# A change to a kernel

A Trainium2 kernel in raw Bass. Each change is traced through the code before it is run; then its result is given, and at the end why.

## The inputs

From the reference program:

~~~python
D_MODEL = 1024
BATCH = 1
SEQ = 256
DEPTH = 1
HEAD_DIM = 64
DILATED_GROUPS = ((128, 1), (512, 4), (2048, 16))
N_DIL = len(DILATED_GROUPS)
HEADS_PER_GROUP = 8
N_ATTN_HEADS = N_DIL * HEADS_PER_GROUP
ATTN_WIDTH = N_ATTN_HEADS * HEAD_DIM
ATTN_OUT_WIDTH = HEADS_PER_GROUP * HEAD_DIM
ATTN_BLOCK = 128
N_REL_BUCKETS = 32
REL_MAX_DISTANCE = 2048
D_INNER = 2 * D_MODEL
SSM_HEAD_DIM = 64
N_SSM_HEADS = D_INNER // SSM_HEAD_DIM
N_SSM_GROUPS = 4
HEADS_PER_SSM_GROUP = N_SSM_HEADS // N_SSM_GROUPS
D_STATE = 128
CONV_WIDTH = 4
SSD_CHUNK = 128
XBC_WIDTH = D_INNER + 2 * N_SSM_GROUPS * D_STATE
N_BRANCHES = 2
D_FF = -(-8 * D_MODEL // (3 * 256)) * 256
IN_PROJ_WIDTH = 3 * ATTN_WIDTH + D_INNER + XBC_WIDTH + N_SSM_HEADS + N_BRANCHES * D_MODEL
EPS = 1e-6
DEPTH_2 = 4
GRID_W = 64
CTX_LEN = 256
N_MIXERS = 3
D_FF_2 = 4 * D_MODEL
GLA_HEADS = 4
GLA_KEY_DIM = D_MODEL // 2
GLA_VAL_DIM = D_MODEL
GLA_DK = GLA_KEY_DIM // GLA_HEADS
GLA_DV = GLA_VAL_DIM // GLA_HEADS
def setup_inputs(seed=0):
    out = dict(first_inputs(seed))
    for name, value in second_inputs(seed + 1).items():
        if name != "x":
            out[name + "_2"] = value
    return out
def setup_inputs(seed=0):
    import zlib
    import numpy as np
    out = dict(_drawn_inputs(seed))
    spreads = {}
    factors = {'norm1_w': 2.782,
     'conv_b': 3.427,
     'ssm_norm_w': 4.72,
     'norm2_w': 3.795,
     'g_norm_mix_2': 5.091,
     'g_norm_mlp_2': 3.401,
     'gla_b_g_2': 4.261,
     'gla_g_head_2': 8.0,
     'conv_b_pw1_2': 43.289,
     'conv_b_dw_2': 37.326,
     'conv_ln_g_2': 43.538,
     'conv_ln_b_2': 178.795,
     'conv_b_pw2_2': 64.0,
     'attn_g_q_2': 28.379,
     'attn_g_k_2': 25.991,
     'd_skip': 2.9}
    for name, (base, spread) in spreads.items():
        noise = np.random.default_rng([zlib.crc32(name.encode()), seed]).standard_normal(out[name].shape)
        drawn = base * np.exp(spread * noise) if base else spread * noise
        out[name] = __import__('jax').numpy.asarray(drawn.astype(out[name].dtype))
    for name, factor in factors.items():
        out[name] = (out[name] * factor).astype(out[name].dtype)
    return out
~~~

## The kernel

This version passes the check below. Parts that the changes do not touch are left out, as marked.

~~~python
from contextlib import ExitStack
import numpy as np
import concourse.bass as bass
from concourse import mybir
F32 = mybir.dt.float32
F32R = mybir.dt.float32r
ALU = mybir.AluOpType
ACT = mybir.ActivationFunctionType
AX = mybir.AxisListType
P = 128
D = 1024
KC = D // P
S = 256
T2 = 2 * S
# ... lines 15 to 17 left out
RAW = 4
# ... lines 19 to 21 left out
HD = 64
GROUP_HEADS = 8
# ... lines 24 to 39 left out
GH = 4
DV = 256
GCH = 64
# ... lines 43 to 45 left out
QH = 16
MODC = 6 * KC
def layout(items):
    at, n = {}, 0
    for name, w in items:
        at[name] = (n, w)
        n += w
    return at, n
VEC, NVEC = layout([
# ... lines 55 to 59 left out
CST, NCST = layout([("ident", P), ("ones", P), ("tri", P), ("blocks", P), ("causal", GCH), ("anticausal", GCH),
                    ("restart", T2), ("strips", 2)])
def constants():
# ... lines 63 to 95 left out
    rope = np.zeros((P, P + 2 * S), np.float32)
# ... lines 97 to 106 left out
class Role:
    def __init__(self, eng, sems):
        self.eng, self.sems, self.n = eng, sems, {}
    def value(self, key):
        return self.n.get(key, 0)
    def next(self, name, k=1, key=None):
        key = key or "w " + name
        self.n[key] = self.n.get(key, 0) + k
        return self.sems[name], self.value(key)
    def made(self, name, k=1):
        self.n["m " + name] = self.n.get("m " + name, 0) + k
        return self.sems[name], k
    def answered(self, made, taken):
        return self.sems[taken], self.value("m " + made)
    def own(self, name):
        return self.sems[name], self.value("m " + name)
SEMS = (["raw_loaded%d" % i for i in range(RAW)] + [
    "params_loaded", "x_loaded", "rel_table", "rel_stored", "rel_loaded0", "rel_loaded1", "wg2_loaded",
    "rope_loaded", "result_ready", "stored",
    "cond_ready", "mod_ready", "mod_taken", "mod_rows", "mod_rows_taken", "hi_ready", "lo_ready", "chunk_ready", "chunk_taken", "part_ready", "part_hi", "part_lo",
    "dve_step", "act_step", "norm_input", "square_ready", "square_summed", "sum_ready", "stat_read", "rstd_ready",
    "gate_ready", "rel_rows", "cin_ready", "conv_ready",
    "scores_ready", "logits_taken", "neg_max", "exp_ready", "recip_ready", "probs_ready", "turned_ready",
    "turned_taken", "values_ready",
    "dt_abs", "dt_log", "dta_ready", "sums_ready", "xs_turned", "xs_taken", "b_turned", "b_taken",
    "toend_in", "toend_exp", "toend_ready", "state_ready", "state_taken", "cb_ready", "cb_taken",
    "spread_ready", "gap_ready", "decay_ready", "spread_exp", "mix_ready", "y_ready", "y_taken",
# ... lines 134 to 140 stand in the diff
        u.extend((what, k) for k in range(n))
    run("q", 6)
    run("k", 6)
    run("v", 6)
    run("attn_branch", 4)
    run("xbc", 12)
    run("dt", 1)
    run("z", 8)
    run("ssm", 8)
    run("gates", 8)
    run("out", 4)
    for p, n in enumerate((8, 8, 6)):
        run(("ffn_in", p), n)
        run(("ffn_out", p), 4)
    for i in range(LAYERS):
        if i % 3 == 0:
            run(("gla_g1", i // 3), 1)
            run(("gla_qk", i // 3), 4)
            run(("gla_v", i // 3), 4)
            run(("gla_r", i // 3), 4)
            run(("gla_out", i // 3), 4)
        elif i % 3 == 1:
# ... lines 163 to 170 stand in the diff
            run((("mlp_out", i), p), 4)
    ring = []
    for n, block in enumerate(u):
# ... lines 174 to 188 left out
    if what in ("q", "k", "v"):
# ... lines 190 to 200 left out
def places(ring):
    split = [p for p, (what, k) in enumerate(ring) if not is_mod(what)]
    plain = [p for p, (what, k) in enumerate(ring) if is_mod(what)]
    at = {}
    for n, p in enumerate(split):
        what, k = ring[p]
# ... lines 207 to 211 left out
def place(nc, ctx):
    b = Buffers()
    def sb(stack, name, shape, dt=F32):
        return stack.enter_context(nc.sbuf_tensor(name, shape, dt))
    b.vec = sb(ctx, "vec", [P, NVEC])
    b.cst = sb(ctx, "cst", [P, NCST])
# ... lines 218 to 221 left out
    b.part = [sb(ctx, f"part{i}", [P, T2]) for i in range(4)]
# ... lines 223 to 227 left out
    b.sg = [sb(ctx, f"sg{i}", [P, T2]) for i in range(2)]
    b.small = sb(ctx, "small", [P, 64])
# ... lines 230 to 258 left out
    b.xn = [sb(ctx, f"xn{n}", [P, KC, T2], F32R) for n in ("hi", "lo")]
    with ExitStack() as st:
        b.hid = [sb(st, f"hid{n}", [P, KC, T2], F32R) for n in ("hi", "lo")]
    with ExitStack() as st:
# ... lines 263 to 269 left out
        b.ends, b.att = two("ends", [P, 8]), two("att", [P, 4, GCH])
        b.qb0 = [sb(st, f"qb{i}", [P, T2]) for i in range(2)]
        b.kdt0 = [sb(st, f"kdt{i}", [P, 4, P]) for i in range(2)]
        b.gs2 = [[b.sg[i][:, j * DV:(j + 1) * DV] for j in range(2)] for i in range(2)]
# ... lines 274 to 277 left out
        b.tap = [sb(st, f"tap{i}", [P, T2]) for i in range(4)]
        b.taps = sb(st, "taps", [P, T2])
    with ExitStack() as st:
# ... lines 281 to 288 stand in the diff
    return b.gqk[:, h, :] if d else b.qb0[h % 2][:]
def turned_keys(b, h, d):
    return b.gqk[:, GH + h, :].rearrange("p (a t) -> p a t", t=P) if d else b.kdt0[h % 2][:]
def decay_buffers(b, h, d):
# ... lines 293 to 298 stand in the diff
    sp.dma_start(b.x[:], dram["x"]).then_inc(R.sems["x_loaded"], 16)
    sp.dma_start(b.rel[:], dram["rel"]).then_inc(R.sems["params_loaded"], 16)
    sp.dma_start(b.relb[:], dram["relb"]).then_inc(R.sems["params_loaded"], 16)
    wall, ring = dram["wall"], dram["ring"]
    split, plain, at = places(ring)
    for pos in range(len(ring)):
        if pos >= RAW:
            before = pos - RAW
            if is_mod(ring[before][0]):
                sp.wait_ge(R.sems["mod_rows"], plain.index(before) + 1)
            else:
                sp.wait_ge(R.sems["lo_ready"], split.index(before) + 1)
# ... lines 311 to 315 left out
def products(nc, b, R, pe, ring):
    mm = nc.tensor.matmul
    g = {"chunks": 0, "unit": 0, "norms": 0, "mods": 0}
    split, plain, at = places(ring)
    bank = b.bank
    cst = lambda name: b.cst[:, CST[name][0]:CST[name][0] + CST[name][1]]
    ident, ones, tri = cst("ident"), cst("ones"), cst("tri")
    def three(out, w, x, first, last):
        (wh, wl), (xh, xl) = w, x
        mm(out, wh, xh, start=first, stop=False)
        mm(out, wh, xl, start=False, stop=False)
        return mm(out, wl, xh, start=False, stop=last)
    def unit(x, t, kc=KC, k0=0, tokens_out=False, fresh=False, single=False):
        s = g["unit"] % SPL
        pe.wait_ge(*R.next("lo_ready"))
        for c in range(1 if single else 2):
# ... lines 332 to 335 left out
            if not tokens_out:
                for k in range(kc):
                    if fresh and c == 0:
                        pe.wait_ge(*R.next("part_lo"))
                    last = three(out[:, 0:t], [w[s][:, k, c * P:(c + 1) * P] for w in (b.whi, b.wlo)],
                                 [h[:, k0 + k, 0:t] for h in x], k == 0, k == kc - 1)
            else:
                tiles = t // P // 2
# ... lines 344 to 356 left out
            pe.wait_ge(R.sems["chunk_taken"], g["chunks"] - 1)
# ... lines 358 to 389 left out
    def stage(n, x, t, fresh=False, beside=None, **kw):
        for k in range(n):
            what, number = ring[split[g["unit"]]]
            unit(x, t, fresh=fresh and k == 0, **kw)
            if beside:
                beside(k)
            mod = mod_beside(what, number)
            if mod:
                mods(mod[0], 1, bank[5], 2 * GAPM if mod[0] else 0)
                if mod[1] == MODU - 1:
                    mod_sums(MODU * (mod[0] + 1) - 1, mod[0], bank[5], 0)
# ... lines 401 to 408 left out
        last = mm(bank[5 + gr][0:GROUP_HEADS, 0:384], b.relb[:, gr * GROUP_HEADS:(gr + 1) * GROUP_HEADS],
                  b.rel[:, 0:384], start=True, stop=True)
    last.then_inc(*R.made("rel_rows"))
    norm_sum(S)
    stage(6, b.xn1, S, fresh=True)
    stage(6, b.xn1, S)
    stage(6, b.xn1, S, tokens_out=True)
    pe.wait_ge(R.sems["chunk_taken"], 2 * at["attn_branch"])
    steps = [(h, qt) for h in range(GROUP_HEADS) for qt in range(2)]
    def scores(n):
        h, qt = steps[n]
        nk = P * (qt + 1)
        base = HD * (h % 2)
        if n >= 2:
            pe.wait_ge(*R.next("logits_taken"))
        for gr in range(NG):
            c = gr * 4 + h // 2
            out = bank[4][:, gr * P:(gr + 1) * P] if qt == 0 else \
                bank[6 + gr // 2][:, (gr % 2) * S:(gr % 2) * S + nk]
            last = mm(out, b.qk[base:base + HD, c, qt * P:(qt + 1) * P],
                      b.qk[base:base + HD, 12 + c, 0:nk], start=True, stop=True)
        last.then_inc(*R.made("scores_ready"))
    before = R.n["w part_lo"]
    def values(n):
        h, qt = steps[n]
        kt = qt + 1
        if n >= 8 and n % 4 == 0:
            pe.wait_ge(R.sems["part_lo"], before + h // 2 - 1)
        base = HD * (h % 2)
        for i in range(NG * kt):
            col = (i // kt) * GROUP_HEADS * HD + h * HD
            last = mm(bank[2 + (h // 2) % 2][base:base + HD, qt * P:(qt + 1) * P],
                      b.v[:, i % kt, col:col + HD], b.turned[n % 2][:, i, :], start=(i == 0),
                      stop=(i == NG * kt - 1))
        last.then_inc(*R.made("values_ready"))
    scores(0)
    for n, (h, qt) in enumerate(steps):
        if n + 1 < len(steps):
            scores(n + 1)
        kt = qt + 1
# ... lines 449 to 459 left out
    stage(4, b.ao, S, kc=4, fresh=True)
    stage(12, b.xn1, S)
    stage(1, b.xn1, S, tokens_out=True)
# ... lines 463 to 465 left out
                pe.wait_ge(R.sems["chunk_taken"], 2 * at["z"])
# ... lines 467 to 475 left out
        last = mm(bank[6][:, ct * 64 + 32:ct * 64 + 64], ones, b.dt[:, 2, ct, :], start=True, stop=True)
    last.then_inc(*R.made("sums_ready"))
    for gr in range(SSM_G):
        last = nc.tensor.transpose(bank[7][:, gr * P:(gr + 1) * P], b.xbc[:, 16 + gr, 0:P], ident)
# ... lines 480 to 526 left out
        norm_sum(S, n=4)
    stage(4, b.big, S, fresh=True)
    stage(4, b.big, S, k0=KC, fresh=True)
    stage(8, b.xn1, S)
    stage(4, b.big, S, fresh=True)
    norm_sum(S)
    for p, n in enumerate((8, 8, 6)):
        stage(n, b.xn1, S, fresh=(p == 0))
        stage(4, b.big, S, kc=n, fresh=True)
    norm_sum(S)
    def gla(i, t):
# ... lines 538 to 560 left out
        def turn(h, c, tiles, out):
            for tt in tiles:
                last = nc.tensor.transpose(out[:, tt * P:(tt + 1) * P], b.go[:, tt, c * P:(c + 1) * P], ident)
            last.then_inc(*R.made("ot_ready"))
# ... lines 565 to 571 left out
        stage(1, b.xn, T2, fresh=True, single=True)
        pe.wait_ge(R.sems["chunk_taken"], 2 * at[("gla_qk", i // 3)])
        stage(4, b.xn, T2, beside=first_gates)
        stage(4, b.xn, T2, tokens_out=True, beside=first_weights)
        for _ in slow_unit(b.xn, t):
            pass
        pe.wait_ge(R.sems["chunk_taken"], 2 * at[("gla_r", i // 3)])
        CHUNK = ((4, 5, 6, 7, 0, 1, 2, 3), (7, 6, 5, 4, 3, 2, 1, 0))
        for h in range(GH):
            ahead = h + 1 < GH
            beside = slow_unit(b.xn, t) if ahead else iter(())
# ... lines 583 to 629 left out
            for _ in beside:
# ... lines 631 to 633 left out
        for c in range(2):
            turn(GH - 1, c, range(2), (turn_bank, gate_bank)[c])
        pe.wait_ge(*R.next("ot_taken", 2))
        pe.wait_ge(R.sems["chunk_taken"], 2 * at[("gla_out", i // 3)])
        stage(4, b.xn, t, fresh=True)
    def conv():
        stage(8, b.xn, T2, fresh=True)
        pe.wait_ge(*R.next("mean_summed", KC - 1))
        mm(bank[5][:, :], ones, b.nmean[:], start=True, stop=True).then_inc(*R.made("mean_ready"))
# ... lines 643 to 700 stand in the diff
            norm_sum(t)
            return
        mods(i + 1, 2, bank[5], m)
# ... lines 704 to 719 left out
def splits_and_functions(nc, b, R, act, ring):
    fn = nc.scalar.activation
    g = {"unit": 0, "taken": 0, "part": 0}
    blocks, plain, at = places(ring)
    bank = b.bank
# ... lines 725 to 734 left out
    def part(dst, src=None, width=None, by_chunk=None):
        if by_chunk is None:
            act.wait_ge(*R.next("part_ready"))
        else:
            act.wait_ge(R.sems["chunk_taken"], by_chunk)
        src = b.part[g["part"] % 4][:, 0:width] if src is None else src
        nc.scalar.copy(dst, src).then_inc(*R.made("part_hi"))
        g["part"] += 1
    def chunk():
        act.wait_ge(*R.next("chunk_ready", 1, "evac"))
    def room():
        act.wait_ge(R.sems["chunk_taken"], R.value("evac") + (-2))
    def stage(n, body=None, last=False):
        for k in range(n):
            if not (last and k == n - 1):
                split()
            if body is None:
                R.n["evac"] = R.n.get("evac", 0) + 2
            else:
                body(k)
            g["taken"] += 1
    def bank_of(c):
        return bank[2 * (g["taken"] % SPL) + c]
    def square(c, src, t):
        if c == 2 or c >= 4:
            act.wait_ge(*R.next("square_summed"))
        fn(b.part[c % 2][:, 0:t], src, ACT.Square).then_inc(*R.made("square_ready"))
    def squares(src, t, n=KC):
        act.wait_ge(*R.next("norm_input"))
        act.wait_ge(R.sems["part_lo"], R.value("m part_hi"))
# ... lines 765 to 770 left out
                act.wait_ge(R.sems["chunk_taken"], R.value("evac"))
# ... lines 772 to 785 left out
    act.wait_ge(R.sems["dve_step"], 1)
# ... lines 787 to 794 left out
    def exponent(n):
        act.wait_ge(*R.next("neg_max"))
        nk = P * (n % 2 + 1)
        fn(b.logits[n % 2][:, :, 0:nk], b.logits[n % 2][:, :, 0:nk], ACT.Exp, bias=b.small[:, 20 + n % 2:21 + n % 2],
           accum_out=b.small[:, 24 + n % 2:25 + n % 2]).then_inc(*R.made("exp_ready"))
    for n in range(2 * GROUP_HEADS):
        exponent(n)
        act.wait_ge(*R.next("recip_ready"))
        nk = P * (n % 2 + 1)
        fn(b.logits[n % 2][:, :, 0:nk], b.logits[n % 2][:, :, 0:nk], ACT.Copy,
           scale=b.small[:, 28 + n % 2:29 + n % 2]).then_inc(*R.made("probs_ready"))
# ... lines 806 to 822 left out
    fn(ab, ab, ACT.Exp, scale=-1.0).then_inc(*R.made("act_step"))
    act.wait_ge(*R.own("act_step"))
    fn(ab, ab, ACT.Ln, bias=1.0).then_inc(*R.made("dt_log"))
# ... lines 826 to 874 left out
    def gla(i, t):
# ... lines 876 to 895 left out
        def output_norm(h, half):
            act.wait_ge(*R.next("o_ready"))
            at = 4 * h + 2 * half
            for tt in range(2):
                fn(b.modrow[:], bank[6 + half][:, tt * DV:(tt + 1) * DV], ACT.Square,
                   accum_out=b.small[:, at + tt:at + tt + 1]).then_inc(*R.made("act_step"))
# ... lines 902 to 910 left out
        def gated_parts(c, n, waits):
            for fc in range(c, c + n):
                act.wait_ge(*R.next("ot_taken", waits if fc == c else 1))
                nc.scalar.copy(b.xn[0][:, fc, 0:t], b.silu[:, fc, 0:t]).then_inc(*R.made("part_hi"))
# ... lines 915 to 958 left out
    def conv():
        def glu(k):
# ... lines 961 to 964 left out
            fn(b.sg[0][:], bank_of(1)[:], ACT.Sigmoid, bias=b.vec[:, bg:bg + 1]).then_inc(*R.made("gate_ready"))
            act.wait_ge(R.sems["chunk_taken"], R.value("evac") - 1)
            for j in range(TAPS_BESIDE):
# ... lines 968 to 971 left out
                fn(b.tap[(k * TAPS_BESIDE + j) % 4][:].rearrange("p (s t) -> p s t", s=2),
                   b.u[:, k, :, tap:tap + S], ACT.Copy, scale=b.vec[:, w:w + 1]).then_inc(*R.made("tap_product"))
        stage(8, glu)
        act.wait_ge(*R.next("mean_ready"))
        fn(b.nmean[:], bank[5][:], ACT.Copy, scale=1.0 / D).then_inc(*R.made("mean_taken"))
        squares(lambda c: b.dw[:, c, :], T2)
        rstd(T2, D)
        for c in range(KC):
            act.wait_ge(*R.next("ln_ready"))
            fn(b.sg[c % 2][:], b.dw[:, c, :], ACT.Sigmoid).then_inc(*R.made("gate_ready"))
# ... lines 982 to 1017 stand in the diff
        if i == 0:
            norm(T2)
        else:
            rstd(T2, D)
# ... lines 1022 to 1028 left out
        rstd(t, D)
        operand_parts(t)
        def hidden(k):
            for c in range(2):
                chunk()
                room()
                fn(b.sg[c][:, 0:t], bank_of(c)[:, 0:t], ACT.Relu).then_inc(*R.made("gate_ready"))
# ... lines 1036 to 1041 left out
def halves_and_mixes(nc, b, R, pool, ring, dram):
    tt = nc.gpsimd.tensor_tensor
    g = {"part": 0}
    split, plain, at = places(ring)
    def part(hi, lo, src=None, width=None):
        pool.wait_ge(*R.next("part_hi"))
        src = b.part[g["part"] % 4][:, 0:width] if src is None else src
        tt(lo, src, hi, ALU.subtract).then_inc(*R.made("part_lo"))
        g["part"] += 1
    def sum_squares(t, n=KC):
        total = b.part[2][:, 0:t]
        for c in range(1, n):
            pool.wait_ge(*R.next("square_ready", 2 if c == 1 else 1))
            if c > 1:
                pool.wait_ge(*R.own("square_summed"))
# ... lines 1057 to 1067 left out
    for h in range(GROUP_HEADS):
# ... lines 1069 to 1071 left out
        pool.dma_start(b.bias[h % 2][:], window).then_inc(R.sems[f"rel_loaded{h % 2}"], 16)
# ... lines 1073 to 1079 left out
        last = tt(b.gap[n % 2][:], b.gap[n % 2][:], b.cbm[:, gr:gr + 1, :].to_broadcast([P, 4, P]), ALU.mult)
# ... lines 1081 to 1096 left out
    for i in range(LAYERS):
# ... lines 1098 to 1100 left out
        if i % 3 == 0:
            pool.wait_ge(R.sems["chunk_taken"], 2 * at[("gla_g1", i // 3)])
# ... lines 1103 to 1105 left out
        elif i % 3 == 1:
            for k in range(KC):
                for j in range(1, TAPS_BESIDE):
                    n = k * TAPS_BESIDE + j
                    pool.wait_ge(*R.next("tap_product", 2 if j == 1 else 1))
                    if j > 1:
                        pool.wait_ge(*R.own("tap_summed"))
                    elif k:
                        pool.wait_ge(*R.own("dw_ready"))
                    tt(b.taps[:], b.tap[n % 4][:], b.tap[(n - 1) % 4][:] if j == 1 else b.taps[:], ALU.add) \
                        .then_inc(*R.made("tap_summed"))
                pool.wait_ge(*R.next("dw_partial"))
                pool.wait_ge(*R.own("tap_summed"))
                tt(b.dw[:, k, :], b.dw[:, k, :], b.taps[:], ALU.add).then_inc(*R.made("dw_ready"))
                if k:
                    pool.wait_ge(*R.own("dw_ready"))
                    if k > 1:
                        pool.wait_ge(*R.own("mean_summed"))
                    tt(b.nmean[:], b.dw[:, k, :], b.dw[:, 0, :] if k == 1 else b.nmean[:], ALU.add) \
                        .then_inc(*R.made("mean_summed"))
# ... lines 1126 to 1132 stand in the diff
        parts(KC, b.xn, t)
        for p in range(4):
            parts(KC, b.hid, t)
def vectors(nc, b, R, dve, ring):
    ttn, sct, stt, cp = nc.vector.tensor_tensor, nc.vector.tensor_scalar, nc.vector.scalar_tensor_tensor, \
        nc.vector.tensor_copy
    g = {"unit": 0, "taken": 0, "part": 0, "rows": 0}
    blocks, plain, at = places(ring)
    bank = b.bank
    def vec(name, c=0, w=1):
        o = VEC[name][0]
        if isinstance(c, int):
            return b.vec[:, o + c:o + c + w]
        return b.vec[:, bass.ds(c + o, w)]
    def cst(name):
        return b.cst[:, CST[name][0]:CST[name][0] + CST[name][1]]
# ... lines 1149 to 1152 left out
    def step(ins):
        ins.then_inc(*R.made("dve_step"))
        dve.wait_ge(*R.own("dve_step"))
    def split():
        u = g["unit"]
        dve.wait_ge(*R.next("hi_ready"))
        ttn(b.wlo[u % SPL][:], b.raw[blocks[u] % RAW][:], b.whi[u % SPL][:], ALU.subtract).then_inc(*R.made("lo_ready"))
        g["unit"] += 1
    def part(width):
        if g["part"] >= 4:
            dve.wait_ge(*R.next("part_lo"))
        g["part"] += 1
        return b.part[(g["part"] - 1) % 4][:, 0:width]
# ... lines 1166 to 1168 left out
    def chunk():
        dve.wait_ge(*R.next("chunk_ready"))
    def bank_of(c):
        return bank[2 * (g["taken"] % SPL) + c]
    def stage(n, body, last=False):
        for k in range(n):
            if not (last and k == n - 1):
                split()
            what, number = ring[blocks[g["taken"]]]
            body(k)
            g["taken"] += 1
            beside = mod_beside(what, number)
            if beside:
                take_rows(bank[5])
                if beside[1] == MODU - 1:
                    m = 2 * GAPM if beside[0] else 0
                    take_mods(beside[0], m, MODU - m, bank[5])
    def take_rows(bank_of_rows):
# ... lines 1187 to 1190 left out
        cp(b.modrow[:], bank_of_rows[:, 0:UC]).then_inc(*R.made("mod_rows_taken"))
        g["rows"] += 1
    def take_mods(layer, k, n, sums):
# ... lines 1194 to 1198 left out
        if k + n == MODU:
            dve.wait_ge(*R.own("mod_taken"))
# ... lines 1201 to 1206 left out
    def take_to(buf, t, off=0, reverse=False, scale=None):
        def body(k):
            for c in range(2):
                chunk()
                dst, src = at_chunk(buf, k * 2 + (off + c)), bank_of(c)[:, 0:t]
                if reverse:
                    dst = dst.rearrange("p (a t) -> p a t", t=P)
                    src = src.rearrange("p (a t) -> p a t", t=P)[:, :, ::-1]
                if scale is None:
                    cp(dst, src).then_inc(*R.made("chunk_taken"))
                else:
                    sct(dst, src, scale, None, ALU.mult).then_inc(*R.made("chunk_taken"))
        return body
    def x_ready():
        cp(b.small[:, 62:63], b.small[:, 63:64]).then_inc(*R.made("norm_input"))
# ... lines 1222 to 1243 left out
        last = ttn(b.reltab[:, gr, :], bank[5 + gr][0:GROUP_HEADS, 0:384],
                   b.rel[0:GROUP_HEADS, 384 * (gr + 1):384 * (gr + 2)], ALU.add)
# ... lines 1246 to 1248 left out
    stage(6, take_to(b.qk, S, reverse=True))
    stage(6, take_to(b.qk, S, off=12))
# ... lines 1251 to 1256 left out
    def front(n):
        h, qt = n // 2, n % 2
        nk = P * (qt + 1)
        L = b.logits[n % 2]
        dve.wait_ge(*R.next("scores_ready"))
        if qt == 0:
            dve.wait_ge(*R.next(f"rel_loaded{h % 2}", 16))
        o = P - P * qt
        if qt == 0:
            stt(L[:, :, 0:nk], bank[4][:, 0:NG * P].rearrange("p (g k) -> p g k", g=NG), HD ** -0.5,
                b.bias[h % 2][:, :, o:o + nk], ALU.mult, ALU.add).then_inc(*R.made("logits_taken"))
        else:
            stt(L[:, 0:2, :], bank[6][:].rearrange("p (g k) -> p g k", g=2), HD ** -0.5,
                b.bias[h % 2][:, 0:2, o:o + nk], ALU.mult, ALU.add).then_inc(*R.made("dve_step"))
            stt(L[:, 2, :], bank[7][:, 0:nk], HD ** -0.5, b.bias[h % 2][:, 2, o:o + nk],
                ALU.mult, ALU.add).then_inc(*R.made("logits_taken"))
            dve.wait_ge(*R.own("dve_step"))
        dve.wait_ge(*R.own("logits_taken"))
        step(nc.vector.tensor_reduce(b.small[:, 16 + n % 2:17 + n % 2], L[:, :, 0:nk], AX.XY, ALU.max))
        sct(b.small[:, 20 + n % 2:21 + n % 2], b.small[:, 16 + n % 2:17 + n % 2], -1.0, None, ALU.mult) \
            .then_inc(*R.made("neg_max"))
    def pair(c):
        dve.wait_ge(*R.next("values_ready", 4))
        cp(part(S).rearrange("p (a t) -> p a t", t=P),
           bank[2 + c % 2][:, 0:S].rearrange("p (a t) -> p a t", t=P)[:, :, ::-1]).then_inc(*R.made("part_ready"))
    front(0)
    for n in range(16):
        kt = n % 2 + 1
# ... lines 1285 to 1292 left out
        last = cp(turned[:, 0:n0, :], bank[0][:, 0:n0 * P].rearrange("p (a t) -> p a t", t=P))
# ... lines 1294 to 1302 left out
    def conv4(k):
        for c in range(2):
            dve.wait_ge(*R.next("cin_ready"))
            R.n["w chunk_ready"] += 1
            ch = k * 2 + c
# ... lines 1308 to 1335 left out
        last = stt(b.dt[:, 2, ct, :], b.dt[:, 3, ct, :], -1.0, b.dt[:, 7, 0, :], ALU.mult, ALU.mult)
# ... lines 1337 to 1346 left out
        last = cp(b.dt[:, 4 + s, :, :], bank[6][:, 0:128].rearrange("p (c s h) -> p s c h", c=2, s=2)[:, s, :, :])
# ... lines 1348 to 1374 left out
    for n in range(16):
# ... lines 1376 to 1379 left out
        for c in range(2):
            ch = quad * 2 + c
# ... lines 1382 to 1396 left out
    for gr in range(SSM_G):
        x_ready()
        dve.wait_ge(*R.next("rstd_ready"))
        for c in range(4):
            ch = 4 * gr + c
# ... lines 1402 to 1413 left out
    def take_gates(k):
        for c in range(2):
            R.n["w chunk_ready"] += 1
            dve.wait_ge(*R.next("gate_ready"))
            ch = 2 * (k % 4) + c
# ... lines 1419 to 1468 left out
    def add_gated(i, v, t):
        def body(k):
            for c in range(2):
                chunk()
                for s, o in streams(t):
                    ch = 2 * k + c
# ... lines 1475 to 1478 left out
    def gla(i, t):
# ... lines 1480 to 1526 left out
        def scale_output(h, half):
            dve.wait_ge(*R.next("osq_ready"))
            for tt in (2 * half, 2 * half + 1):
                col = 32 + 4 * h + tt
# ... lines 1531 to 1546 left out
        def qk(k):
            for c in range(2):
                chunk()
                ch = 2 * k + c
                scale = (D // 2 // GH) ** -0.5 if k < 2 else 1.0
# ... lines 1552 to 1556 left out
        def vtake(k):
            for c in range(2):
                chunk()
                cp(b.gv[:, 2 * c:2 * c + 2, k * UC:(k + 1) * UC], bank_of(c)[:].rearrange("p (a n) -> p a n", a=2)) \
                    .then_inc(*R.made("chunk_taken"))
            if k == 0:
                dve.wait_ge(*R.own("chunk_taken"))
                decay(0, 0)
                decay(0, 1)
            elif k < 3:
                take_weights(0, k - 1)
# ... lines 1568 to 1622 left out
    def conv(i):
        for c in range(KC):
            for o in (0, PADT + S):
                nc.vector.memset(b.u[:, c, :, o:o + PADT], 0.0).then_inc(*R.made("dve_step"))
        dve.wait_ge(*R.own("dve_step"))
        def glu(k):
# ... lines 1629 to 1631 left out
            stt(u, bank_of(0)[:].rearrange("p (s t) -> p s t", s=2), vec("pw1_b", k),
                b.sg[0][:].rearrange("p (s t) -> p s t", s=2), ALU.add, ALU.mult).then_inc(*R.made("chunk_taken"))
            chunk()
            dve.wait_ge(*R.own("chunk_taken"))
            acc = b.dw[:, k, :].rearrange("p (s t) -> p s t", s=2)
            w = lambda tap: vec("dw_w", k * TAPS + tap)
            sct(acc, b.u[:, k, :, 0:S], w(0), vec("dw_b", k), ALU.mult, ALU.add).then_inc(*R.made("chunk_taken"))
            dve.wait_ge(*R.own("chunk_taken"))
# ... lines 1640 to 1647 left out
        for c in range(KC):
            ttn(b.dw[:, c, :], b.dw[:, c, :], b.nmean[:], ALU.subtract).then_inc(*R.made("dve_step"))
        x_ready()
        dve.wait_ge(*R.next("rstd_ready"))
# ... lines 1652 to 1658 left out
        def take(k):
            for c in range(2):
                chunk()
                ch = 2 * k + c
                step(sct(b.sg[c][:], bank_of(c)[:], vec("pw2_b", ch), None, ALU.add))
                for s, o in streams(T2):
                    last = stt(b.x[:, ch, o:o + S], b.sg[c][:, o:o + S], mcol(i, 2, ch, s),
                               b.x[:, ch, o:o + S], ALU.mult, ALU.add)
                last.then_inc(*R.made("chunk_taken"))
        stage(4, take)
    def silu(c):
# ... lines 1670 to 1722 stand in the diff
        t = S if i == LAYERS - 1 else T2
        norm_mod(i, 0, T2)
# ... lines 1725 to 1731 left out
        def hidden(k):
            for c in range(2):
                chunk()
# ... lines 1735 to 1740 left out
    cp(b.small[:, 60:61], b.small[:, 63:64]).then_inc(*R.made("result_ready"))
# ... lines 1742 to 1748 left out
        sems = {n: ctx.enter_context(nc.semaphore(n)) for n in SEMS}
# ... lines 1750 to 1765 left out
def lay_out(a):
# ... lines 1767 to 1773 left out
    cols = {
# ... lines 1775 to 1781 left out
        "g_k": np.tile(a["attn_g_k_2"][0], 2)[:, None],
# ... lines 1783 to 1785 left out
    vec = np.concatenate([cols[n] for n in VEC], axis=1)
# ... lines 1787 to 1798 left out
    att = a["attn_w_qkv_2"][0]
    kv = D + 4 * HD
    def one(what, k):
# ... lines 1802 to 1842 left out
        if what == "ssm":
            return a["w_ssm_branch"][0][(k // 4) * D:(k // 4 + 1) * D, (k % 4) * UC:(k % 4 + 1) * UC]
# ... lines 1845 to 1847 left out
            return a["w_out"][0][:, c]
        if what == "pw1":
            w = a["conv_w_pw1_2"][0]
# ... lines 1851 to 1860 stand in the diff
        return a["attn_w_out_2"][0][:, c]
    plan = unit_plan()
    wall = np.empty((len(plan), P, UW), np.float32)
    for n, (what, k) in enumerate(plan):
# ... lines 1865 to 1871 left out
    cst, rel, rope = constants()
    return {"x": x, "vec": vec, "cst": cst, "rel": rel, "relb": relb, "wall": wall, "wg2": wg2, "rope": rope}
# ... lines 1874 to 1885 left out
~~~

## The check

Each version is built for the chip and then run in the instruction-level simulator with its race detector on. The run must end, and the outputs must be finite and agree with the reference within bounds. A version can fail by a data race, a semaphore race, a deadlock, NaN or inf, wrong values, a read of memory that it has not written, or a refusal by the build. The simulator fills memory that was never written with NaN and refuses most reads of bytes that still belong to an earlier tile.

## Change 1, to the kernel above

~~~diff
--- before.py
+++ after.py
@@ -134,7 +134,7 @@
     "zg_ready", "z_ready", "zlog_ready", "cum_ready", "expb_ready", "gaps_ready", "kd_exp", "kd_ready",
     "kdt_ready", "kdt_taken", "att_ready", "att_taken", "s_ready", "s_taken", "o_ready", "o_taken", "osq_ready",
     "ot_ready", "ot_taken", "tap_product", "tap_summed", "dw_partial", "dw_ready", "mean_summed", "mean_ready", "mean_taken", "centred", "ln_ready",
-    "head_squares", "heads_summed", "qstat_read", "qn_ready", "rot_ready", "rot_taken"])
+    "diag_ready", "head_squares", "heads_summed", "qstat_read", "qn_ready", "rot_ready", "rot_taken"])
 def unit_plan():
     u = []
     def run(what, n):
@@ -163,8 +163,9 @@
             run("pw1", 8)
             run("pw2", 4)
         else:
-            run("att_qk", 6)
+            run("att_k", 2)
             run("att_v", 1)
+            run("att_q", 4)
             run("att_out", 4)
         for p in range(4):
             run((("mlp_in", i), p), 4)
@@ -281,8 +282,9 @@
         b.rope = sb(st, "rope", [P, P + 2 * S])
         b.aqk = sb(st, "aqk", [P, 12, T2])
         b.av = sb(st, "av", [P, 4, UC])
-        b.prob = [sb(st, f"prob{i}", [P, T2]) for i in range(3)]
-        b.pt = [sb(st, f"pt{i}", [P, 4, P]) for i in range(2)]
+        b.prob = [[sb(st, f"prob{i}{j}", [P, T2]) for j in range(2)] for i in range(2)]
+        b.pt = [[sb(st, f"pt{i}{j}", [P, 4, P]) for j in range(2)] for i in range(2)]
+        b.diag = [[sb(st, f"diag{i}{j}", [P, P]) for j in range(2)] for i in range(2)]
     b.bank = [ctx.enter_context(nc.psum_tensor(f"bank{i}", [P, 512], F32)) for i in range(8)]
     return b
 def gated_queries(b, h, d):
@@ -293,6 +295,9 @@
     if (h, d) == (0, 1):
         return [b.silu[:, KC - 1 - n, :] for n in range(5)]
     return [a[:] for a in b.part] + [b.rstd[:]]
+HEADS_OF_BLOCK = ((8, 9), (10, 11), (), (0, 1), (2, 3), (4, 5), (6, 7))
+PAIR_STEPS = [(j, qt) for j in range(QH // 2) for qt in (0, 2, 1, 3)]
+SCORE_BANKS, TURNED_BANKS, VALUE_BANKS = ((0, 1), (6, 7)), (4, 5), (2, 3)
 def loads(nc, b, dram, R, sp):
     sp.dma_start(b.vec[:], dram["vec"]).then_inc(R.sems["params_loaded"], 16)
     sp.dma_start(b.cst[:], dram["cst"]).then_inc(R.sems["params_loaded"], 16)
@@ -643,58 +648,82 @@
         norm_sum(T2)
         stage(4, b.xn, T2, fresh=True)
     def attention():
-        stage(6, b.xn, T2, fresh=True)
-        stage(1, b.xn, T2, tokens_out=True)
+        def head_sums(u):
+            for n, c in enumerate(HEADS_OF_BLOCK[u]):
+                pe.wait_ge(*R.next("head_squares"))
+                if u:
+                    pe.wait_ge(*R.next("qstat_read"))
+                mm(bank[4 + n][:, :], cst("blocks"), b.part[n][:, :], start=True, stop=True) \
+                    .then_inc(*R.made("heads_summed"))
+        def rotate(u):
+            if u == 0:
+                pe.wait_ge(R.sems["rope_loaded"], 16)
+            for n, c in enumerate(HEADS_OF_BLOCK[u]):
+                pe.wait_ge(*R.next("qn_ready"))
+                if u:
+                    pe.wait_ge(*R.next("rot_taken"))
+                mm(bank[6 + n][:, 0:S], b.rope[:, 0:P], b.aqk[:, c, 0:S], start=True, stop=True) \
+                    .then_inc(*R.made("rot_ready"))
+        def heads_before(u):
+            if u >= 1:
+                head_sums(u - 1)
+            if u >= 2:
+                rotate(u - 2)
+        def scores(n):
+            j, qt = PAIR_STEPS[n]
+            keys = slice(0, T2) if qt < 2 else slice(S, T2)
+            if n >= 2:
+                pe.wait_ge(*R.next("exp_ready", 2))
+            for odd in range(2):
+                base = HD * odd
+                mm(bank[SCORE_BANKS[n % 2][odd]][:, 0:keys.stop - keys.start],
+                   b.aqk[base:base + HD, j, qt * P:(qt + 1) * P],
+                   b.aqk[base:base + HD, 8 + j // 2, keys], start=True, stop=True).then_inc(*R.made("scores_ready"))
+        def turn(n):
+            tiles = 4 if PAIR_STEPS[n][1] < 2 else 2
+            for odd in range(2):
+                pe.wait_ge(*R.next("diag_ready"))
+                if n:
+                    pe.wait_ge(*R.next("turned_taken"))
+                for i in range(tiles):
+                    last = mm(bank[TURNED_BANKS[odd]][:, i * P:(i + 1) * P],
+                              b.prob[n % 2][odd][:, i * P:(i + 1) * P], b.diag[n % 2][odd][:], start=True, stop=True)
+                last.then_inc(*R.made("turned_ready"))
+        def values(n):
+            j, qt = PAIR_STEPS[n]
+            tiles = range(4) if qt < 2 else range(2, 4)
+            pe.wait_ge(R.sems["turned_taken"], turned_before + 2 * (n + 1))
+            if n % 4 == 0 and j >= 2:
+                pe.wait_ge(R.sems["part_lo"], parts_before + j - 1)
+            for i, kt in enumerate(tiles):
+                for odd in range(2):
+                    base = HD * odd
+                    last = mm(bank[VALUE_BANKS[j % 2]][base:base + HD, qt * P:(qt + 1) * P],
+                              b.av[:, kt, (j // 2) * HD:(j // 2 + 1) * HD], b.pt[n % 2][odd][:, i, :],
+                              start=(i == 0), stop=(i == len(tiles) - 1))
+            last.then_inc(*R.made("values_ready"))
+        stage(2, b.xn, T2, fresh=True, beside=heads_before)
+        stage(1, b.xn, T2, tokens_out=True, beside=lambda k: heads_before(2))
+        stage(4, b.xn, T2, beside=lambda k: heads_before(3 + k))
         pe.wait_ge(R.sems["chunk_taken"], 2 * at["att_out"])
-        pe.wait_ge(R.sems["rope_loaded"], 16)
-        for c in range(12):
-            pe.wait_ge(*R.next("head_squares"))
-            if c >= 2:
-                pe.wait_ge(*R.next("qstat_read"))
-            mm(bank[4 + c % 2][:, :], cst("blocks"), b.part[c % 2][:, :], start=True, stop=True) \
-                .then_inc(*R.made("heads_summed"))
-            pe.wait_ge(*R.next("qn_ready"))
-            if c >= 2:
-                pe.wait_ge(*R.next("rot_taken"))
-            mm(bank[6 + c % 2][:, 0:S], b.rope[:, 0:P], b.aqk[:, c, 0:S], start=True, stop=True) \
-                .then_inc(*R.made("rot_ready"))
+        scores(0)
+        head_sums(6)
+        rotate(5)
+        rotate(6)
+        pe.wait_ge(*R.next("rot_taken", 2))
+        scores(1)
         pe.wait_ge(*R.next("qstat_read", 2))
-        pe.wait_ge(*R.next("rot_taken", 2))
-        steps = [(h, qt) for h in range(QH) for qt in range(4)]
-        score_bank, turned_bank = (4, 5, 1), (6, 7)
-        def scores(n):
-            h, qt = steps[n]
-            base = HD * (h % 2)
-            keys = slice(0, T2) if qt < 2 else slice(S, T2)
-            mm(bank[score_bank[n % 3]][:, 0:keys.stop - keys.start],
-               b.aqk[base:base + HD, h // 2, qt * P:(qt + 1) * P],
-               b.aqk[base:base + HD, 8 + h // 4, keys], start=True, stop=True).then_inc(*R.made("scores_ready"))
-        def values(n):
-            h, qt = steps[n]
-            tiles = range(4) if qt < 2 else range(2, 4)
-            pe.wait_ge(*R.next("turned_taken"))
-            if n % 8 == 0 and n >= 16:
-                pe.wait_ge(R.sems["part_lo"], before + h // 2 - 1)
-            base = HD * (h % 2)
-            for i, kt in enumerate(tiles):
-                last = mm(bank[2 + (h // 2) % 2][base:base + HD, qt * P:(qt + 1) * P],
-                          b.av[:, kt, (h // 4) * HD:(h // 4 + 1) * HD], b.pt[n % 2][:, i, :],
-                          start=(i == 0), stop=(i == len(tiles) - 1))
-            last.then_inc(*R.made("values_ready"))
-        before = R.n["w part_lo"]
-        scores(0)
-        scores(1)
-        for n, (h, qt) in enumerate(steps):
-            if n + 2 < len(steps):
+        turned_before, parts_before = R.value("w turned_taken"), R.value("w part_lo")
+        R.next("exp_ready", 2 * GROUP_HEADS)
+        for n in range(len(PAIR_STEPS)):
+            if n + 2 < len(PAIR_STEPS):
                 scores(n + 2)
-            pe.wait_ge(*R.next("probs_ready"))
-            for i in range(4 if qt < 2 else 2):
-                last = nc.tensor.transpose(bank[turned_bank[n % 2]][:, i * P:(i + 1) * P],
-                                           b.prob[n % 3][:, i * P:(i + 1) * P], ident)
-            last.then_inc(*R.made("turned_ready"))
+            turn(n)
             if n:
                 values(n - 1)
-        values(len(steps) - 1)
+        R.next("turned_taken", 2)
+        R.next("exp_ready", 4)
+        values(len(PAIR_STEPS) - 1)
         stage(4, b.xn, T2, fresh=True)
     def gap_sum(i, t, m):
         if i == LAYERS - 1:
@@ -982,36 +1011,50 @@
             part(b.xn[0][:, c, :], width=T2)
         stage(4, taken_squares(T2))
     def attention():
-        stage(7)
-        act.wait_ge(*R.next("norm_input"))
-        for c in range(12):
-            fn(b.part[c % 2][:], b.aqk[:, c, :], ACT.Square).then_inc(*R.made("head_squares"))
-            act.wait_ge(*R.next("heads_summed"))
-            if c >= 2:
-                act.wait_ge(*R.next("qn_ready"))
-            fn(b.sg[c % 2][:], bank[4 + c % 2][:], ACT.Ln, bias=b.small[:, 63:64], scale=1.0 / HD) \
-                .then_inc(*R.made("qstat_read"))
-            act.wait_ge(*R.own("qstat_read"))
-            fn(b.sg[c % 2][:], b.sg[c % 2][:], ACT.Exp, scale=-0.5).then_inc(*R.made("rstd_ready"))
-        steps = [(h, qt) for h in range(QH) for qt in range(4)]
-        score_bank = (4, 5, 1)
+        def head_rstd(u):
+            for n, c in enumerate(HEADS_OF_BLOCK[u]):
+                act.wait_ge(*R.next("heads_summed"))
+                if u:
+                    act.wait_ge(*R.next("qn_ready"))
+                fn(b.sg[n][:], bank[4 + n][:], ACT.Ln, bias=b.small[:, 63:64], scale=1.0 / HD) \
+                    .then_inc(*R.made("qstat_read"))
+                act.wait_ge(*R.own("qstat_read"))
+                fn(b.sg[n][:], b.sg[n][:], ACT.Exp, scale=-0.5).then_inc(*R.made("rstd_ready"))
+        def head_squares(u):
+            if u:
+                head_rstd(u - 1)
+            for n, c in enumerate(HEADS_OF_BLOCK[u]):
+                R.n["evac"] += 1
+                act.wait_ge(R.sems["chunk_taken"], R.value("evac"))
+                fn(b.part[n][:], b.aqk[:, c, :], ACT.Square).then_inc(*R.made("head_squares"))
+            if not HEADS_OF_BLOCK[u]:
+                R.n["evac"] += 2
         def exponent(n):
-            nk = T2 if steps[n][1] < 2 else S
+            nk = T2 if PAIR_STEPS[n][1] < 2 else S
             act.wait_ge(*R.next("neg_max"))
-            fn(b.prob[n % 3][:, 0:nk], bank[score_bank[n % 3]][:, 0:nk], ACT.Exp,
-               bias=b.small[:, 20 + n % 3:21 + n % 3], scale=HD ** -0.5,
-               accum_out=b.small[:, 24 + n % 3:25 + n % 3]).then_inc(*R.made("exp_ready"))
-        exponent(0)
-        for n, (h, qt) in enumerate(steps):
-            if n + 1 < len(steps):
-                exponent(n + 1)
-            nk = T2 if qt < 2 else S
+            for odd in range(2):
+                col = 2 * (n % 2) + odd
+                fn(b.prob[n % 2][odd][:, 0:nk], bank[SCORE_BANKS[n % 2][odd]][:, 0:nk], ACT.Exp,
+                   bias=b.small[:, 20 + col:21 + col], scale=HD ** -0.5,
+                   accum_out=b.small[:, 24 + col:25 + col]).then_inc(*R.made("exp_ready"))
+        def diagonal(n):
             act.wait_ge(*R.next("recip_ready"))
-            fn(b.prob[n % 3][:, 0:nk], b.prob[n % 3][:, 0:nk], ACT.Copy,
-               scale=b.small[:, 28 + n % 3:29 + n % 3]).then_inc(*R.made("probs_ready"))
-            if n % 8 == 1 and n > 1:
-                part(b.xn[0][:, n // 8 - 1, :], width=T2)
+            o = CST["ident"][0]
+            for odd in range(2):
+                col = 28 + 2 * (n % 2) + odd
+                fn(b.diag[n % 2][odd][:], b.cst[:, o:o + P], ACT.Copy, scale=b.small[:, col:col + 1]) \
+                    .then_inc(*R.made("diag_ready"))
+        stage(2, head_squares)
+        stage(1, lambda k: head_squares(2))
+        stage(4, lambda k: head_squares(3 + k))
+        head_rstd(6)
+        for n in range(len(PAIR_STEPS)):
+            exponent(n)
+            diagonal(n)
+            if n >= 5 and n % 4 == 1:
+                part(b.xn[0][:, n // 4 - 1, :], width=T2)
         part(b.xn[0][:, KC - 1, :], width=T2)
+        R.next("qn_ready", 2)
         stage(4, taken_squares(T2))
     for i in range(LAYERS):
         t = S if i == LAYERS - 1 else T2
@@ -1126,7 +1169,7 @@
             sum_squares(T2)
             parts(KC, b.xn, T2)
         else:
-            pool.wait_ge(R.sems["chunk_taken"], 2 * at["att_qk"] + 4)
+            pool.wait_ge(R.sems["chunk_taken"], 2 * at["att_k"] + 2)
             pool.dma_start(b.rope[:], dram["rope"]).then_inc(R.sems["rope_loaded"], 16)
             parts(KC, b.xn, T2)
         sum_squares(t)
@@ -1670,53 +1713,79 @@
         dve.wait_ge(*R.next("gate_ready"))
         ttn(part(T2), b.dw[:, c, :], b.sg[c % 2][:], ALU.mult).then_inc(*R.made("part_ready"))
     def attention(i):
-        stage(6, take_to(b.aqk, T2))
-        def vtake(k):
-            for c in range(2):
+        cos, sin = b.rope[:, P:P + S], b.rope[:, P + S:P + 2 * S]
+        def scale_heads(u):
+            for n, c in enumerate(HEADS_OF_BLOCK[u]):
+                dve.wait_ge(*R.next("rstd_ready"))
+                stt(b.aqk[:, c, :], b.aqk[:, c, :], vec("g_q" if c < 8 else "g_k"), b.sg[n][:], ALU.mult,
+                    ALU.mult).then_inc(*R.made("qn_ready"))
+        def take_rotated(u):
+            for n, c in enumerate(HEADS_OF_BLOCK[u]):
+                dve.wait_ge(*R.next("rot_ready"))
+                ttn(b.part[2][:, 0:S], bank[6 + n][:, 0:S], sin, ALU.mult).then_inc(*R.made("dve_step"))
+                step(ttn(b.part[2][:, S:T2], b.aqk[:, c, 0:S], cos, ALU.mult))
+                ttn(b.aqk[:, c, 0:S], b.part[2][:, 0:S], b.part[2][:, S:T2], ALU.add).then_inc(*R.made("rot_taken"))
+                dve.wait_ge(*R.own("rot_taken"))
+        def take_heads(u):
+            for n, ch in enumerate(HEADS_OF_BLOCK[u]):
                 chunk()
-                cp(b.av[:, 2 * c:2 * c + 2, :], bank_of(c)[:].rearrange("p (a n) -> p a n", a=2)) \
-                    .then_inc(*R.made("chunk_taken"))
-        stage(1, vtake)
-        x_ready()
-        dve.wait_ge(R.sems["rope_loaded"], 16)
-        cos, sin = b.rope[:, P:P + S], b.rope[:, P + S:P + 2 * S]
-        for c in range(12):
-            dve.wait_ge(*R.next("rstd_ready"))
-            stt(b.aqk[:, c, :], b.aqk[:, c, :], vec("g_q" if c < 8 else "g_k"), b.sg[c % 2][:], ALU.mult,
-                ALU.mult).then_inc(*R.made("qn_ready"))
-            dve.wait_ge(*R.next("rot_ready"))
-            ttn(b.part[2][:, 0:S], bank[6 + c % 2][:, 0:S], sin, ALU.mult).then_inc(*R.made("dve_step"))
-            step(ttn(b.part[2][:, S:T2], b.aqk[:, c, 0:S], cos, ALU.mult))
-            ttn(b.aqk[:, c, 0:S], b.part[2][:, 0:S], b.part[2][:, S:T2], ALU.add).then_inc(*R.made("rot_taken"))
-        steps = [(h, qt) for h in range(QH) for qt in range(4)]
-        score_bank, turned_bank = (4, 5, 1), (6, 7)
-        def front(n):
-            nk = T2 if steps[n][1] < 2 else S
-            dve.wait_ge(*R.next("scores_ready"))
-            m = b.small[:, 16 + n % 3:17 + n % 3]
-            step(nc.vector.tensor_reduce(m, bank[score_bank[n % 3]][:, 0:nk], AX.X, ALU.max))
-            sct(b.small[:, 20 + n % 3:21 + n % 3], m, -(HD ** -0.5), None, ALU.mult).then_inc(*R.made("neg_max"))
+                cp(b.aqk[:, ch, :], bank_of(n)[:]).then_inc(*R.made("chunk_taken"))
+            if not HEADS_OF_BLOCK[u]:
+                for c in range(2):
+                    chunk()
+                    cp(b.av[:, 2 * c:2 * c + 2, :], bank_of(c)[:].rearrange("p (a n) -> p a n", a=2)) \
+                        .then_inc(*R.made("chunk_taken"))
+            if u >= 2:
+                if u == 2:
+                    dve.wait_ge(R.sems["rope_loaded"], 16)
+                take_rotated(u - 2)
+            if u >= 1:
+                dve.wait_ge(*R.own("chunk_taken"))
+                scale_heads(u - 1)
+        def maxima(n):
+            nk = T2 if PAIR_STEPS[n][1] < 2 else S
+            dve.wait_ge(*R.next("scores_ready", 2))
+            col = 2 * (n % 2)
+            for odd in range(2):
+                nc.vector.tensor_reduce(b.small[:, 16 + col + odd:17 + col + odd],
+                                        bank[SCORE_BANKS[n % 2][odd]][:, 0:nk], AX.X, ALU.max) \
+                    .then_inc(*R.made("dve_step"))
+            dve.wait_ge(*R.own("dve_step"))
+            sct(b.small[:, 20 + col:22 + col], b.small[:, 16 + col:18 + col], -(HD ** -0.5), None, ALU.mult) \
+                .then_inc(*R.made("neg_max"))
         def inverse(n):
-            dve.wait_ge(*R.next("exp_ready"))
-            nc.vector.reciprocal(b.small[:, 28 + n % 3:29 + n % 3], b.small[:, 24 + n % 3:25 + n % 3]) \
+            col = 2 * (n % 2)
+            dve.wait_ge(*R.next("exp_ready", 2))
+            nc.vector.reciprocal(b.small[:, 28 + col:30 + col], b.small[:, 24 + col:26 + col]) \
                 .then_inc(*R.made("recip_ready"))
-        def pair(c):
-            dve.wait_ge(*R.next("values_ready", 8))
-            cp(part(T2), bank[2 + c % 2][:]).then_inc(*R.made("part_ready"))
-        front(0)
-        front(1)
-        inverse(0)
-        for n, (h, qt) in enumerate(steps):
-            if n + 1 < len(steps):
-                inverse(n + 1)
-            if n + 2 < len(steps):
-                front(n + 2)
-            nt = 4 if qt < 2 else 2
-            dve.wait_ge(*R.next("turned_ready"))
-            cp(b.pt[n % 2][:, 0:nt, :], bank[turned_bank[n % 2]][:, 0:nt * P].rearrange("p (a t) -> p a t", t=P)) \
-                .then_inc(*R.made("turned_taken"))
-            if n % 8 == 0 and n:
-                pair(n // 8 - 1)
+        def take_turned(n):
+            nt = 4 if PAIR_STEPS[n][1] < 2 else 2
+            for odd in range(2):
+                dve.wait_ge(*R.next("turned_ready"))
+                cp(b.pt[n % 2][odd][:, 0:nt, :],
+                   bank[TURNED_BANKS[odd]][:, 0:nt * P].rearrange("p (a t) -> p a t", t=P)) \
+                    .then_inc(*R.made("turned_taken"))
+        def pair(j):
+            dve.wait_ge(*R.next("values_ready", 4))
+            cp(part(T2), bank[VALUE_BANKS[j % 2]][:]).then_inc(*R.made("part_ready"))
+        stage(2, take_heads)
+        stage(1, lambda k: take_heads(2))
+        stage(4, lambda k: take_heads(3 + k))
+        maxima(0)
+        take_rotated(5)
+        scale_heads(6)
+        take_rotated(6)
+        for n in range(len(PAIR_STEPS)):
+            if n == 0:
+                inverse(0)
+            if n + 1 < len(PAIR_STEPS):
+                maxima(n + 1)
+            if n:
+                take_turned(n - 1)
+                inverse(n)
+            if n >= 5 and n % 4 == 1:
+                pair(n // 4 - 1)
+        take_turned(len(PAIR_STEPS) - 1)
         pair(KC - 1)
         stage(4, add_gated(i, 2, T2))
     for i in range(LAYERS):
@@ -1851,10 +1920,10 @@
             return np.concatenate([w[:, k * P:(k + 1) * P], w[:, D + k * P:D + (k + 1) * P]], axis=1)
         if what == "pw2":
             return a["conv_w_pw2_2"][0][:, c]
-        if what == "att_qk":
-            if k < 4:
-                return att[:, c]
-            heads = [att[:, D + (2 * (k - 4) + n) * HD:D + (2 * (k - 4) + n + 1) * HD] for n in range(2)]
+        if what == "att_q":
+            return att[:, c]
+        if what == "att_k":
+            heads = [att[:, D + (2 * k + n) * HD:D + (2 * k + n + 1) * HD] for n in range(2)]
             return np.concatenate([heads[0], heads[0], heads[1], heads[1]], axis=1)
         if what == "att_v":
             return att[:, kv:kv + UC]
~~~

### Trace

1. Hunks in order.
 - `SEMS` gains "diag_ready".
 - `unit_plan`: att_qk(6), att_v(1) become att_k(2), att_v(1), att_q(4).
 - `place`: `prob` 2×2, `pt` 2×2, new `diag` 2×2.
 - New tables `HEADS_OF_BLOCK`, `PAIR_STEPS`, `SCORE_BANKS` (0,1)/(6,7), `TURNED_BANKS` 4,5, `VALUE_BANKS` 2,3.
 - PE: head sums and rotations sit beside the projection; head pairs share a step; transposes become matmuls by `diag`.
 - ACT: squares beside projection; `diagonal` replaces scaling of probabilities; the `norm_input` wait goes.
 - Pool: the rope load waits for `2 * at["att_k"] + 2`.
 - DVE: `take_heads`, `maxima`, `inverse`, `take_turned`, `pair`; `x_ready()` goes.
 - `lay_out`: att_q and att_k columns.

2. Names and weights. Unit 0 holds chunks 8,9, unit 1 10,11, unit 2 values, units 3–6 chunks 0–7, as `HEADS_OF_BLOCK` says. Key unit k takes kv heads 2k+n, each doubled; formerly 2(k-4)+n with k=4,5, the same columns. Pair j reads key chunk `8 + j // 2`; query heads 2j, 2j+1 belong to kv head j//2, and `b.av` uses the same index. No printed use of "att_qk" remains. Lines 174–188 and 190–200 are unseen, including whether a modulation block stands beside these units.

3. Space. prob grows 6144 to 8192 bytes, pt 4096 to 8192, diag adds 2048: 8192 more. The printed stack is rope 2560 + aqk 24576 + av 4096 + 18432 = 49664 bytes. It overlays other stacks whose sizes are partly left out, so no total can be formed; `hid` alone is 32768 in the same region.

4. Does the first Square into `b.part[0]` overtake Pool's last read, now that `norm_input` is gone? ACT first waits for `chunk_taken` of chunk 8. That chunk was copied after `chunk_ready`, whose PE unit had `fresh=True` and waited for `part_lo` at every k. Pool was therefore finished. The DVE use of part[2] follows the same chain. Both sides of norm_input vanished together, so its count stays balanced.

5. Projection pipeline, u=0..6. PE `heads_before(u)` does head_sums(u-1), rotate(u-2). ACT body u does head_rstd(u-1), then squares u. DVE body u copies, take_rotated(u-2), scale_heads(u-1).
 - u=1: PE sums chunks 8,9 after squares 0; ACT writes sg[0], sg[1]; DVE scales 8,9 after `own("chunk_taken")`.
 - u=2: head_sums(1) waits qstat 1,2; rotate(0) waits for rope and qn 1,2; ACT head_rstd(1) waits qn 1,2. DVE copies values, rotates 8,9, scales 10,11. Rope waits only for unit 0's chunks, already taken, so no cycle.
 - u=3: block 2 is empty; rotate(1) waits rot_taken 1,2, made in DVE body 2.
 - u=5: rotate(3) waits qn 5,6, from DVE body 4, and rot_taken 3,4, from body 3.
 - u=6: rotate(4) waits rot_taken 5,6, from body 5.
 Every wait is met by an earlier body or an earlier instruction of the same body. Part[n] is rewritten only after heads_summed; bank 4+n only after qstat_read; bank 6+n only after rot_taken.

6. ACT counts: evac rises one per chunk and two for the empty block, 14 in all, matching seven units. qn_ready waits are 10, then `R.next("qn_ready", 2)` makes 12. PE qstat and rot waits are 10+2 each.

7. Is `scores(0)` issued before chunk 0 is rotated? It needs chunks 0 and 8. rotate(4) already waited for six rot_taken: 8,9,10,11,0,1. Banks 0,1 are free by `2 * at["att_out"]`. The tail then runs: DVE maxima(0), take_rotated(5), scale_heads(6), take_rotated(6); PE head_sums(6), rotate(5), rotate(6); ACT head_rstd(6), waiting qn 9,10 from body 6. It drains. Scores(1) enters banks 6,7 after all twelve rot_taken, and turn(0) enters 4,5 after all twelve qstat_read.

8. PE baseline for `exp_ready`: the first attention made 16, one for each of `2 * GROUP_HEADS`; no printed PE line waited on them. `R.next("exp_ready", 16)` advances the counter, so scores(2) waits for 18, both exponents of step 0. scores(31) waits for 16+60; adding 4 gives all 64. turned_taken: turn(n) reaches 2n, values(n) waits 2(n+1), the last 64, and 62+2 is booked.

9. Suspicion: scores(n) is issued before turn(n-2), so does exponent(n) overwrite `prob[n % 2]` while PE reads it? neg_max(n) alone does not order it. ACT runs diagonal(n-1) first, which waits for recip_ready(n-1). DVE iteration n-1 is maxima(n), `take_turned(n - 1)` of its own index, namely n-2, then inverse(n-1). take_turned(n-2) waited for both turned_ready. For n=2: recip(1) follows take_turned(0). The overwrite is ordered.

10. Other reuse.
 - `diag`: diagonal(n) follows inverse(n), after take_turned(n-1), so turn(n-2) has ended.
 - `pt`: turned_ready(n) follows values(n-2) on PE; the Trainium skill's tensor-engine page states matmuls complete in program order.
 - small 20–23: maxima(n) follows inverse(n-2), which waited for both exponents.
 - small 24–27: exponent(n) follows recip(n-2).
 - small 28–31: take_turned(n-2) implies diag_ready(n-2) was consumed.
 - Score banks: exp_ready follows neg_max, so both readers are done.
 - Turned banks: odd 0 waits count 2(n-1)+1, odd 1 waits 2n, matching the copy order.

11. Values. PAIR_STEPS 0,2,1,3 gives nk 512,256,512,256, using 4,2,4,2 tiles. The two halves interleave open groups in one bank, on partitions 0–63 and 64–127. The PSUM page of the Trainium skill says starts clear per bank × 32-partition quadrant, so neither clears the other. Later qt groups clear only bits of finished columns. The scores' row tiles go to different banks.

12. Pairs. pair(0) at DVE n=5 needs values 0–3, issued by PE iteration 4. ACT's part at n=5 follows diagonal(5), whose inverse precedes pair(0). values(8) waits parts_before+1, that is, pair 0; values(28) waits +6, pair 5. At n=31, pair(6) is not due (31%4=3); n=29 does pair(6), and pair(7) follows the loop. Eight parts match Pool's `parts(KC, b.xn, T2)`.

13. Arithmetic. `prob.T @ diag` is the transposed tile with each query column times its reciprocal. fp32 operands are in SBUF, output is in PSUM, N=128. Probability sums come from accum_out, before scaling, and reciprocal takes two adjacent columns. All are legal.

14. No fault is found in printed lines. The riskiest new access is exponent(n) over `prob[n % 2]`, closed by `act.wait_ge(*R.next("recip_ready"))` in diagonal(n-1), since that inverse follows take_turned(n-2). Residual risk lies in hidden lines and the space total. A pass is forecast.

Verdict before the run: it passes the check (chance of passing: 82 in 100).

### Result

The version passed the check. It also gave the right result on a Trainium2 chip.

## Why change 1 passed

A near version deadlocked:

~~~text
DeadlockException: Deadlock detected!
simulate(): machine quiescent with 12 timeline(s) still parked — deadlock:
  Core 0: PL waits for DVE, DVE waits for PE, PE waits for PL.
  Core 0: PL is stuck at I-23187 (DMACopy, kernel.py:1172): chunk_taken (Sem122) is 380 and must be >= 382. DVE I-26872 (TensorCopy, kernel.py:1731) would add 1, but DVE is stuck at it; 182 more instructions would add to it.
  Core 0: DVE is stuck at I-26872 (TensorCopy, kernel.py:1731): chunk_ready (Sem121) is 380 and must be >= 381. PE I-12634 (Matmult, kernel.py:332) would add 1, but comes 25 instructions after I-12602, where PE is stuck; 182 more instructions would add to it.
[cut]
~~~

From that version to this one:

~~~diff
--- before.py
+++ after.py
@@ -649,5 +649,4 @@
         stage(4, b.xn, T2, fresh=True)
     def attention():
-        pe.wait_ge(R.sems["rope_loaded"], 16)
         def head_sums(u):
             for n, c in enumerate(HEADS_OF_BLOCK[u]):
@@ -658,4 +657,6 @@
                     .then_inc(*R.made("heads_summed"))
         def rotate(u):
+            if u == 0:
+                pe.wait_ge(R.sems["rope_loaded"], 16)
             for n, c in enumerate(HEADS_OF_BLOCK[u]):
                 pe.wait_ge(*R.next("qn_ready"))
~~~

The place that could most easily have broken is the rope load. Pool issues it only after `pool.wait_ge(R.sems["chunk_taken"], 2 * at["att_k"] + 2)`, so the first key unit must have been multiplied on PE and copied on DVE. A PE wait on `rope_loaded` ahead of that unit therefore waits on its own later work.

The near version had that wait as the first statement of `attention()`. Its message names the resulting ring. PL holds the DMACopy, with `chunk_taken` at 380 and 382 needed. DVE's TensorCopy I-26872 needs `chunk_ready` at 381. PE's I-12634, which would add it, stands 25 instructions after I-12602, where PE is stuck. The message as printed does not name PE's semaphore; `rope_loaded` is likely, since PE is said to wait for PL and the moved wait is the line that differs.

This version puts the wait under `if u == 0:` in `rotate`. `rotate(0)` is first called from `heads_before(2)`, which `beside` runs after the value unit's matmuls. By then both key units are issued, and DVE copies them without needing rope; its own wait is under `if u == 2:`, after that body's copies. So 382 is reached. The rule, that an in-order stream must not wait ahead of the work its waker needs, comes from the code and the message.

The trace in hindsight. The forecast was right. Step 5 decided the point the near version got wrong: "Rope waits only for unit 0's chunks, already taken, so no cycle". The message's 380 and 382 agree, the two chunks of unit 0 making the difference. Step 14 instead named the overwrite of `prob[n % 2]` as riskiest; that access is ordered as step 9 says, but the near run broke elsewhere. Step 3 left the space total open and step 2 the unseen lines of the unit plan; the pass settles that the build found room and that the ring is consistent. The chip run gave the right result as well.

To carry over. When loading a constant is gated on progress of a stage, check that each engine feeding that stage waits for the load only after issuing the work that opens the gate. Do this again whenever the wait or the gate is moved.
